# A change to a kernel

A Trainium2 kernel in Tile. Each change is traced through the code before it is run; then its result is given, and at the end why.

## The inputs

From the reference program:

~~~python
D_MODEL = 1024
BATCH = 1
SEQ = 512
DEPTH = 1
DEC_BATCH = 1
DEC_SEQ = 64
PAST_LEN = 1024
CHUNK = 64
EPS = 1e-6
D_FF = 4096
SSD_HEADS = 16
SSD_HEAD_DIM = 64
SSD_WIDTH = SSD_HEADS * SSD_HEAD_DIM
SSD_GROUPS = 4
SSD_STATE = 128
SSD_CONV = 4
SSD_CONV_DIM = SSD_WIDTH + 2 * SSD_GROUPS * SSD_STATE
ATT_HEADS = 8
ATT_HEAD_DIM = 64
ATT_WIDTH = ATT_HEADS * ATT_HEAD_DIM
ATT_LEFT_CHUNKS = 8
ATT_PAST = ATT_LEFT_CHUNKS * CHUNK
REL_CLIP = 128
MLSTM_HEADS = 4
MLSTM_HEAD_DIM = 128
MLSTM_WIDTH = MLSTM_HEADS * MLSTM_HEAD_DIM
IN_SIZES = (SSD_WIDTH, SSD_CONV_DIM, SSD_HEADS,
            ATT_WIDTH, ATT_WIDTH, ATT_WIDTH,
            MLSTM_WIDTH, MLSTM_WIDTH, MLSTM_WIDTH, MLSTM_WIDTH, MLSTM_HEADS, MLSTM_HEADS,
            3 * D_MODEL)
IN_DIM = sum(IN_SIZES)
kernel_name = "hybrid_streaming_ssd_band_mlstm_step"
~~~

The reference program's inputs, by name, type and shape:

~~~text
x_prompt: float32 [1, 512, 1024]
x_sample: float32 [1, 64, 1024]
cache_attn_k: float32 [1, 1, 512, 8, 64]
cache_attn_v: float32 [1, 1, 512, 8, 64]
state_ssd: float32 [1, 1, 16, 64, 128]
state_ssd_conv: float32 [1, 1, 3, 2048]
state_mlstm_c: float32 [1, 1, 4, 128, 128]
state_mlstm_n: float32 [1, 1, 4, 128]
state_mlstm_m: float32 [1, 1, 4]
norm_ffn1: float32 [1, 1024]
w_ffn1_in: float32 [1, 1024, 8192]
w_ffn1_out: float32 [1, 4096, 1024]
norm_mix: float32 [1, 1024]
w_in: float32 [1, 1024, 9752]
ssd_conv_w: float32 [1, 4, 2048]
ssd_conv_b: float32 [1, 2048]
ssd_dt_bias: float32 [1, 16]
ssd_a_log: float32 [1, 16]
ssd_d: float32 [1, 16]
ssd_norm: float32 [1, 1024]
attn_rel_bias: float32 [1, 257, 8]
mlstm_gate_bias: float32 [1, 8]
mlstm_norm: float32 [1, 512]
w_proj_ssd: float32 [1, 1024, 1024]
w_proj_attn: float32 [1, 512, 1024]
w_proj_mlstm: float32 [1, 512, 1024]
w_out: float32 [1, 1024, 1024]
norm_ffn2: float32 [1, 1024]
w_ffn2_in: float32 [1, 1024, 8192]
w_ffn2_out: float32 [1, 4096, 1024]
final_norm: float32 [1024]
~~~

## The kernel

This version passes the check below. Parts that the changes do not touch are left out, as marked.

~~~python
from collections import deque
from contextlib import ExitStack, contextmanager, nullcontext
from functools import partial
import numpy as np
import concourse.bass as bass
import concourse.tile as tile
from concourse import mybir
from concourse.masks import make_identity
F32 = mybir.dt.float32
F32R = mybir.dt.float32r
AF = mybir.ActivationFunctionType
ALU = mybir.AluOpType
AX = mybir.AxisListType
T = 576
TP = 512
HALVES = ((0, 256), (256, 320))
CH = [(0, 128), (128, 128), (256, 128), (384, 128), (512, 64)]
NB = 63
NS = 115
FH = 288
NPLAIN = 4
BUFS = {"g": 9, "t": 5, "P": 4, "Q": 2, "bias": 2}
FBUFS = {"P": 5, "g": 5, "s": 3}
WBUFS = {"wr": 5, "wx": 4, "wy": 2, "ph": 6, "pl": 6}
PBUFS = {"s": 2, "x": 2, "v": 1}
NWARM = 14
AHEAD = 5
EVAC = 300
NGATES = {10: 0, 11: 4}
STAY = (8, 9, 10, 11)
ORDER = [(c[0], int(c[1])) for c in "a0 a1 m0 s0 a2 a3 s1 m1 s2 m2 s3 m3".split()]
TC = {"schedule_with_timeline_sim": True}
C_G1, C_GM, C_GS, C_G2, C_GF = 0, 8, 16, 24, 32
C_D = 40
C_CW = 48
C_CB = 112
C_ML = 128
C_GB = 132
C_AL = 183
C_M0 = 134
C_CS = 135
C_N = 203
O_Z, O_X, O_B, O_C, O_DT = 0, 1024, 2048, 2560, 3072
O_AQ, O_AK, O_AV = 3088, 3600, 4112
O_MQ, O_MK, O_MV, O_MO, O_MI, O_MF = 4624, 5136, 5648, 6160, 6672, 6676
O_GS, O_GA, O_GM = 6680, 7704, 8728
class Rows(list):
    def __getitem__(self, at):
        p, k, t = at
        return super().__getitem__(k)[p, t]
class Hybrid:
    def __init__(self, ctx, tc, I, O):
        self.tc, self.nc, self.I, self.O = tc, tc.nc, I, O
        self.op = None
        self.stay = {}
        self.plan = []
        self.splan = []
        self.ahead = {}
        self.between = None
        self.b_i = 0
        self.behind = 0
        self.jobs, self.gap, self.side = deque(), 0, iter(())
        nc = self.nc
        self.const = ctx.enter_context(tc.tile_pool(name="const", bufs=1))
        self.dram = ctx.enter_context(tc.tile_pool(name="scr", bufs=1, space=bass.MemoryType.DRAM))
        c = self.const
        self.R1 = c.tile([128, 8, T], F32, name="R1")
        self.rs = c.tile([128, T], F32, name="rs")
        self.small = ctx.enter_context(tc.tile_pool(name="small", bufs=8, reuse_waits="tile"))
        self.wt = ctx.enter_context(tc.tile_pool(name="wt", bufs=1, reuse_waits="tile"))
        self.xs = self.dram.tile([128, 8, T], F32, name="xs")
        self.ys = [self.dram.tile([128, T], F32, name=f"ys{i}") for i in range(16)]
        self.gs = [self.dram.tile([128, T], F32, name=f"gs{i}") for i in range(24)]
        self.scr = self.dram.tile([24, T], F32, name="scr_rows")
    @contextmanager
    def pools(self, name, **which):
        with ExitStack() as s:
            for n, kw in which.items():
                kw = kw or {}
                setattr(self, n, s.enter_context(self.tc.tile_pool(name=name + n, bufs=1, reuse_waits="tile", **kw)))
            yield
    PS = dict(space=bass.MemoryType.PSUM)
    def operand_tiles(self, pool):
        TG, ops = {}, {}
        for group in ((self.T_X1,), (self.T_X4,), (self.T_X3, self.T_A11), (self.T_A22,), (self.T_A21, self.T_X2)):
            n = len(group)
            hl = [pool.tile([128, n, 4, FH], F32R, name=f"T{p}{n}{group[0]}") for p in "HL"]
            TG[group[0]] = hl
            for i, t in enumerate(group):
                ops[t] = [v[:, i, :, :] for v in hl]
        return TG, ops
    def pair_of(self, pool, shape, names):
        return [pool.tile(shape, F32R, name=n) for n in names]
    @contextmanager
    def ffn_phase(self, name):
        with self.wide(name), self.pools(name, tp=None, wp=None):
            self.mixer = False
            self.TG, self.T = self.operand_tiles(self.tp)
            self.hidden = ExitStack()
            self.hidden_tiles(name)
            yield
            self.hidden.close()
    @contextmanager
    def wide(self, name):
        with self.pools(name, acc=self.PS, psp=self.PS):
            self.pbufs = {"x": 2}
            self.banks, self.bank_i = 6, 0
            yield
    def hidden_tiles(self, name):
        self.hidden.close()
        self.hidden.enter_context(self.pools(name, yp=dict(side="right"), qp=dict(side="right")))
        self.sqp = self.qp, {"na": 1, "sq": 2}
        self.YH, self.YL = self.pair_of(self.yp, [128, 8, T], ("YH", "YL"))
    def t(self, tag, shape=(128, T)):
        pool = self.gp if tag == "g" else self.fp
        return pool.tile(list(shape), F32, name=tag, tag=tag, bufs=BUFS[tag])
    def P(self, shape=(128, T)):
        pool, bufs = (self.fp, BUFS["P"]) if self.mixer else (self.wp, FBUFS["P"])
        return pool.tile(list(shape), F32, name="P", tag="P", bufs=bufs)
    def Q(self, shape=(128, 5, 128)):
        return self.fp.tile(list(shape), F32, name="Q", tag="Q", bufs=BUFS["Q"])
    def unit(self, shape, tag, bufs):
        return self.fp.tile(list(shape), F32, name=tag, tag=tag, bufs=bufs)
    def b(self, step, r0):
        i = 2 + self.b_i % 2 * 3
        self.b_i += 1
        self.nc.scalar.dma_start(self.R1[:, i:i + 2, :], self.rows(r0, 128, step))
        return [self.R1[:, i + j, :] for j in range(3)]
    def bank(self):
        i = self.bank_i % self.banks
        self.bank_i += 1
        return self.acc.tile([128, 512], F32, name="acc", tag=f"acc{i}", bufs=1)
    def half_bank(self, i):
        return self.acc.tile([128, 512], F32, name="acc", tag=f"acc{i}", bufs=1)[:, :FH]
    def ps(self, tag):
        return self.psp.tile([128, 512], F32, name="ps_" + tag, tag=tag, bufs=self.pbufs[tag])
    def squares(self, tag):
        pool, bufs = self.sqp
        if pool is self.op:
            return self.op.tile([128, T], F32, name=bufs[tag], tag=bufs[tag], bufs=2)[:, :320]
        return pool.tile([128, 320], F32, name=tag, tag=tag, bufs=bufs[tag])
    def sm(self):
        return self.small.tile([128, 8], F32, name="sm", tag="sm")
    def setup(self):
        nc, c = self.nc, self.const
        self.cst = c.tile([128, C_N], F32, name="cst")
        self.ones = c.tile([128, 128], F32, name="ones")
        nc.gpsimd.memset(self.ones, 1.0)
        self.mhalf = c.tile([128, 1], F32, name="mhalf")
        nc.gpsimd.memset(self.mhalf, -0.5)
        nc.gpsimd.tensor_tensor(self.sm()[:, 0:2], self.ones[:, 0:2], self.mhalf.broadcast_to([128, 2]), op=ALU.pow)
        warm = self.ps("x")
        for _ in range(NWARM):
            nc.tensor.matmul(warm[:, :128], self.ones, self.ones, start=True, stop=True)
        self.ident = c.tile([128, 128], F32, name="ident")
        make_identity(nc, self.ident)
        self.mask = c.tile([128, 128], F32, name="mask")
        nc.gpsimd.affine_select(out=self.mask, in_=self.ones, compare_op=ALU.is_ge, fill=0.0,
                                base=0, pattern=[[1, 128]], channel_multiplier=-1)
        self.zero = c.tile([128, 3], F32, name="zero")
        nc.gpsimd.memset(self.zero, 0.0)
    def weights(self, desc):
        if desc in self.ahead:
            return self.ahead.pop(desc)
        i = len(self.plan)
        self.plan.append(desc)
        return [self.weight_half(i, c) for c in (0, 512)]
    def weight_half(self, i, c):
        w = self.ring("wr")
        self.wload = self.nc.sync.dma_start(w, self.I["wblk"][i][:, c:c + 512]).ins
        return self.parts(w)
    def ring(self, tag, dt=F32, shape=(128, 512)):
        pool = self.gp if tag == "wy" else self.wt
        return pool.tile(list(shape), dt, name=tag, tag=tag, bufs=WBUFS[tag])
    def parts(self, src):
        return self.split(src, self.ring("ph", F32R), self.ring("pl", F32R))
    def col(self, name, n0):
        return (name, 0, 1024, n0, 128), [(0, 128, 8)]
    def matmuls(self, ps, h, parts, c0, step, nk, xh, xl, k0, ks=None):
        nc = self.nc
        a, n = HALVES[h]
        for k in ks or range(nk):
            o = k * step + c0
            hi, lo = parts[o // 512]
            wsl = slice(o % 512, o % 512 + 128)
            for i, (wt, xx) in enumerate(((hi, xh), (hi, xl), (lo, xh))):
                last = nc.tensor.matmul(ps[:, :n], wt[:, wsl], xx[:, k0 + k, a:a + n],
                                        start=(k == 0 and i == 0), stop=(k == nk - 1 and i == 2))
        return last.ins
    def gemm(self, tiles, xh, xl, k0=0, half_major=False, order=(0, 1), between=None):
        if half_major:
            wt = {}
            for h in order:
                if h == order[0] and between:
                    a, n = HALVES[h]
                    made = []
                    for desc, outs in tiles:
                        wt[desc] = self.weights(desc)
                        made.append((wt[desc], self.bank(), outs[0][1]))
                    for group in (made[:2], made[2:]):
                        for k in range(8):
                            for parts, ps, _ in group:
                                last = self.matmuls(ps, h, parts, 0, 128, 8, xh, xl, k0, (k,))
                    with self.tc.issue_after(last):
                        between()
                    for _, ps, evac in made:
                        evac(h, ps[:, :n], slice(a, a + n))
                    continue
                for desc, outs in tiles:
                    if desc not in wt:
                        wt[desc] = self.weights(desc)
                    for c0, evac in outs:
                        a, n = HALVES[h]
                        ps = self.bank()
                        self.matmuls(ps, h, wt[desc], c0, desc[4], desc[2] // 128, xh, xl, k0)
                        evac(h, ps[:, :n], slice(a, a + n))
            return
        for desc, outs in tiles:
            wt = self.weights(desc)
            for c0, evac in outs:
                for h in range(2):
                    a, n = HALVES[h]
                    ps = self.bank()
                    self.matmuls(ps, h, wt, c0, desc[4], desc[2] // 128, xh, xl, k0)
                    evac(h, ps[:, :n], slice(a, a + n))
    def split(self, src, hi, lo):
        self.cast = self.nc.scalar.copy(hi, src).ins
        self.nc.vector.tensor_tensor(lo, src, hi.bitcast(F32), op=ALU.subtract)
        return hi, lo
    def sumsq(self, x, k, h, acc, first=None):
        nc = self.nc
        a, n = HALVES[h]
        if first is True or first is None and k == 0:
            nc.scalar.activation(acc[:, :n], x[:, k, a:a + n], AF.Square)
            return
        sq = self.squares("sq")
        nc.scalar.activation(sq[:, :n], x[:, k, a:a + n], AF.Square)
        nc.vector.tensor_tensor(acc[:, :n], acc[:, :n], sq[:, :n], op=ALU.add)
    def rsqrt(self, r, src, m, scale, eps=1e-6):
        nc = self.nc
        first = nc.vector.tensor_scalar(r[:, :m], src, scale, eps, op0=ALU.mult, op1=ALU.add)
        second = nc.gpsimd.tensor_tensor(r[:, :m], r[:, :m], self.mhalf.broadcast_to([128, m]), op=ALU.pow)
        return first.ins, second.ins
    def total(self, sqs, n, pt):
        for c in range((n + 127) // 128):
            L = min(128, n - c * 128)
            for i, sq in enumerate(sqs):
                last = self.nc.tensor.matmul(pt[:L, c:c + 1], sq[:, c * 128:c * 128 + L], self.ones[:, 0:1],
                                             start=(i == 0), stop=(i == len(sqs) - 1))
        return last.ins
    def spread(self, pt, n):
        nc = self.nc
        r = self.sm()
        m = n // 128
        first = self.rsqrt(r, pt[:, :m], m, 1.0 / 1024)
        if n % 128:
            nc.vector.tensor_scalar(r[:64, m:m + 1], pt[:64, m:m + 1], 1.0 / 1024, 1e-6, op0=ALU.mult, op1=ALU.add)
            nc.gpsimd.tensor_tensor(r[:64, m:m + 1], r[:64, m:m + 1], self.mhalf[:64], op=ALU.pow)
        ps = self.ps("x")
        self.turned_out(ps, r, n)
        return ps, first
    def turned_out(self, ps, r, n):
        for c in range((n + 127) // 128):
            L = min(128, n - c * 128)
            self.nc.tensor.matmul(ps[:, c * 128:c * 128 + L], r[:L, c:c + 1].broadcast_to([L, 128]),
                                  self.ident[:L, :L], start=True, stop=True)
    def scaled(self, x, g0, hi, lo, k, sl, tile=False):
        nc = self.nc
        g = self.cst[:, g0 + k:g0 + k + 1]
        x = x if tile else x[:, k, sl]
        first = nc.scalar.activation(hi[:, k, sl], x, AF.Copy, scale=g)
        nc.vector.scalar_tensor_tensor(lo[:, k, sl], x, g, hi[:, k, sl].bitcast(F32),
                                       op0=ALU.mult, op1=ALU.subtract)
        return first.ins
    def norm(self, x, g0, hi, lo):
        nc = self.nc
        with self.tc.high_priority(offset=1500):
            for h, (a, n) in enumerate(HALVES):
                sl = slice(a, a + n)
                acc = self.squares("na")
                for k in range(8):
                    self.scaled(x, g0, hi, lo, k, sl)
                    self.sumsq(x, k, h, acc)
                pt = self.ps("x")
                self.total([acc], n, pt)
                nc.scalar.copy(self.rs[:, sl], self.spread(pt, n)[0][:, :n])
    def norm_first(self, x, g0, hi, lo):
        nc, tc = self.nc, self.tc
        cut = [slice(a, a + n) for a, n in HALVES]
        def behind(*which):
            order = ExitStack()
            for i in which:
                order.enter_context(tc.issue_after(i))
            return order
        def squared(h):
            n = HALVES[h][1]
            acc = self.s0.tile([128, 320], F32, name="na0", tag="na0", bufs=2)[:, :n]
            for k in range(8):
                sq = self.s0.tile([128, 320], F32, name="sq0", tag="sq0", bufs=3)[:, :n] if k else acc
                nc.scalar.activation(sq, x[:, k, cut[h]], AF.Square)
                if k:
                    nc.vector.tensor_tensor(acc, acc, sq, op=ALU.add)
            return acc
        def finish():
            pt, r = self.ps("x"), self.sm()
            with tc.high_priority(offset=1500):
                for h, at in ((0, 0), (1, 2)):
                    self.total([acc[h]], HALVES[h][1], pt[:, at:])
                self.rsqrt(r, pt[:, :4], 4, 1.0 / 1024)
                nc.vector.tensor_scalar(r[:64, 4:5], pt[:64, 4:5], 1.0 / 1024, 1e-6, op0=ALU.mult, op1=ALU.add)
                nc.gpsimd.tensor_tensor(r[:64, 4:5], r[:64, 4:5], self.mhalf[:64], op=ALU.pow)
                for h, at in ((0, 0), (1, 2)):
                    ps = self.ps("x")
                    self.turned_out(ps, r[:, at:], HALVES[h][1])
                    nc.scalar.copy(self.rs[:, cut[h]], ps[:, :HALVES[h][1]])
        with behind(self.cast_first[0]):
            for k in range(8):
                scaled = self.scaled(x, g0, hi, lo, k, cut[0])
        with behind(scaled, self.cast_first[1]):
            acc = [squared(0)]
        for k in range(8):
            scaled = self.scaled(x, g0, hi, lo, k, cut[1])
        with behind(scaled):
            acc.append(squared(1))
        yield
        finish()
    def norm_out(self, x, g0, out):
        nc = self.nc
        with self.tc.high_priority(offset=1500):
            for h in (1, 0):
                a, n = HALVES[h]
                sl = slice(a, a + n)
                acc = self.squares("na")
                pt = self.ps("x")
                for k in range(8):
                    if h == 0 and k == 7:
                        sq = self.squares("sq")
                        nc.scalar.activation(sq[:, :n], x[:, k, sl], AF.Square)
                        self.total([acc, sq], n, pt)
                    else:
                        self.sumsq(x, k, h, acc)
                    nc.scalar.activation(x[:, k, sl], x[:, k, sl], AF.Copy, scale=self.cst[:, g0 + k:g0 + k + 1])
                if h:
                    self.total([acc], n, pt)
                    ps, _ = self.spread(pt, n)
                    rb = self.rs[:, :320]
                    nc.scalar.copy(rb, ps[:, :n])
                else:
                    r = self.sm()
                    self.rsqrt(r, pt[:, :2], 2, 1.0 / 1024)
        tr = [self.bank() for _ in range(4)]
        for k in range(8):
            for c in range(2):
                nc.tensor.transpose(tr[2 * c + k // 4][:, (k % 4) * 128:(k % 4 + 1) * 128],
                                    x[:, k, c * 128:(c + 1) * 128], self.ident)
        for i in range(4):
            o = self.ring("wr")
            if i % 2:
                nc.vector.tensor_scalar(o, tr[i], r[:, i // 2:i // 2 + 1], None, op0=ALU.mult)
            else:
                nc.scalar.activation(o, tr[i], AF.Copy, scale=r[:, i // 2:i // 2 + 1])
            eng = nc.sync if i % 2 else nc.scalar
            eng.dma_start(out[0][i // 2 * 128:(i // 2 + 1) * 128, i % 2 * 512:(i % 2 + 1) * 512], o)
        a, n = HALVES[1]
        sl = slice(a, a + n)
        for k in range(8):
            eng = nc.gpsimd if k % 2 else nc.vector
            eng.tensor_tensor(x[:, k, sl], x[:, k, sl], rb, op=ALU.mult)
            if k % 4 == 3:
                nc.sync.dma_start(out[1].rearrange("(k p) t -> p k t", p=128)[:, k - 3:k + 1, :], x[:, k - 3:k + 1, sl])
    def operands(self, x, g0, kk):
        nc = self.nc
        put = lambda src, t: self.split(src, *(v[:, :, kk, :] for v in self.TG[t]))
        buf = lambda tag: self.op.tile([128, 2, FH], F32, name=tag, tag=tag, bufs=2)
        b1, b2 = buf("xk"), buf("xk")
        for xk, k in ((b1, kk), (b2, kk + 4)):
            nc.vector.scalar_tensor_tensor(xk.rearrange("p h t -> p (h t)"), x[:, k, :],
                                           self.cst[:, g0 + k:g0 + k + 1], self.rs, op0=ALU.mult, op1=ALU.mult)
        put(b1[:, 0:1, :], self.T_X4)
        put(b2[:, 1:2, :], self.T_X1)
        d1 = buf("xd")
        nc.vector.tensor_tensor(d1, b1, b2[:, 1:2, :].broadcast_to([128, 2, FH]), op=ALU.subtract)
        put(d1, self.T_X3)
        d2 = buf("xd")
        nc.vector.tensor_tensor(d2[:, 0, :], b1[:, 1, :], b1[:, 0, :], op=ALU.subtract)
        nc.vector.tensor_tensor(d2[:, 1, :], b2[:, 0, :], b1[:, 0, :], op=ALU.subtract)
        put(d2, self.T_A21)
        d3 = buf("xd")[:, 0:1, :]
        nc.vector.tensor_tensor(d3, b2[:, 1:2, :], b2[:, 0:1, :], op=ALU.subtract)
        put(d3, self.T_A22)
    T_X3, T_A11, T_A21, T_X2, T_A22, T_X4, T_X1 = range(7)
    def fetch_sums(self, desc):
        nc = self.nc
        i = len(self.splan)
# ... lines 395 to 404 left out
        def add():
            with self.tc.issue_after(self.sums_after):
                nc.gpsimd.dma_start(x12, src[:, 1:3, :], accum_op=ALU.add)
        return {"x12": x12, "src": src}, add
    def fetch(self, raw):
        for q in (2, 3, 0) if self.mixer else (0, 2, 3):
            raw[q] = self.ring("wr")
            self.nc.sync.dma_start(raw[q], raw["src"][:, q, :])
    def operand(self, raw, t):
        x12 = raw["x12"]
        add = lambda o, one, two: self.nc.gpsimd.tensor_tensor(o, one, two, op=ALU.add)
# ... lines 416 to 425 left out
        return self.parts({self.T_X1: x12[:, 0, :], self.T_X2: x12[:, 1, :], self.T_X3: x3, self.T_X4: x4,
                           self.T_A11: raw[0], self.T_A22: raw[2], self.T_A21: raw[3]}[t])
    def stream(self, seq, order, banks):
        uses = [(n - d, t) for n in range(len(seq) + 1) for d, t in order if 0 <= n - d < len(seq)]
        raw, ops, st, begin = {}, {}, {}, {}
        def make(n, t):
            for m in range(n, min(n + 3, len(seq))):
                if m not in raw:
                    raw[m], begin[m] = self.fetch_sums(seq[m][0])
                if m in begin and (m < n + 2 or t == self.T_X3):
                    begin.pop(m)()
                if m < n + 2 and 0 not in raw[m]:
                    self.fetch(raw[m])
            ops[n, t] = self.operand(raw[n], t)
# ... lines 440 to 453 left out
    def pairs(self, seq):
        nc = self.nc
        order = ((0, self.T_X1), (0, self.T_A11), (1, self.T_A22), (0, self.T_X4), (0, self.T_X3), (1, self.T_X2),
                 (0, self.T_A21))
        H = (slice(0, FH), slice(FH, T))
        def tmp(ps, scale):
            o = self.gp.tile([128, FH], F32, name="uv", tag="uv", bufs=4)
            with self.tc.high_priority(offset=EVAC):
                nc.scalar.activation(o, ps, AF.Copy, scale=scale)
            return o
        def emit(ps, scale, other=None, op=None):
            def go(dst, a=0, b=FH, func=None):
                with self.tc.high_priority(offset=EVAC):
                    if other is None:
                        nc.scalar.activation(dst, ps[:, a:b], func or AF.Copy, scale=scale)
                        return
                    nc.vector.scalar_tensor_tensor(dst, ps[:, a:b], scale, other[:, a:b], op0=ALU.mult, op1=op)
                if func:
                    nc.scalar.activation(dst, dst, func)
            return go
# ... lines 474 to 495 left out
    def tick(self):
        next(self.side, None)
        if self.gap:
            self.gap -= 1
        while not self.gap and self.jobs:
            gap = next(self.jobs[0], None)
            if gap is None:
                self.jobs.popleft()
            else:
                self.gap = gap
    def drain(self):
        for _ in self.side:
            pass
        for job in self.jobs:
            for _ in job:
                pass
        self.jobs.clear()
    def plain(self, tiles, half_major=False):
        def evac(scale, put):
            def go(h, ps, sl):
                def emit(dst, a=0, b=None, func=None):
                    b = ps.shape[1] if b is None else b
                    self.nc.vector.scalar_tensor_tensor(dst, ps[:, a:b], scale, self.rs[:, sl.start + a:sl.start + b],
                                                        op0=ALU.mult, op1=ALU.mult)
                    if func:
                        self.nc.scalar.activation(dst, dst, func)
                put(h, sl, emit)
            return go
        self.gemm([((name, 0, 1024, c, 128), [(0, evac(scale, put))]) for (name, c), scale, put in tiles],
                  self.XH, self.XL, half_major=half_major)
    def product(self, ps, ops, moving, start):
        self.tick()
        hi, lo = ops
        th, tl = moving
        for kk in range(4):
            wsl = slice(kk * 128, (kk + 1) * 128)
            for i, (wt, xx) in enumerate(((hi, th), (hi, tl), (lo, th))):
                self.nc.tensor.matmul(ps, wt[:, wsl], xx[:, kk, :], start=(start and kk == 0 and i == 0),
                                      stop=(kk == 3 and i == 2), skip_group_check=True)
    def swiglu(self, done):
        nc = self.nc
        s = {}
        def on(t, ps):
            if t == self.T_X1:
                s["g"] = self.wp.tile([128, 2, FH], F32, name="g", tag="g", bufs=FBUFS["g"])
# ... lines 541 to 559 left out
    def residual(self, x, m, done):
        parts = {self.T_X1: (0, 1, 0.5), self.T_A11: (0, 1, 0.5), self.T_X3: (1, 1, -0.5), self.T_X4: (1, 0, 0.5),
                 self.T_A22: (1, 0, -0.5), self.T_A21: (1, 1, 0.5), self.T_X2: (0, 0, 0.5)}
        def on(t, ps):
            e, h, scale = parts[t]
            o = x[:, 2 * m + e, h * FH:(h + 1) * FH]
            self.nc.vector.scalar_tensor_tensor(o, ps, scale, o, op0=ALU.mult, op1=ALU.add)
            if t == self.T_X2 and done:
                done()
        return on
# ... lines 570 to 587 left out
    def hidden_parts(self, slot, g):
        self.split(g.rearrange("p h t -> p (h t)"), self.YH[:, slot, :], self.YL[:, slot, :])
        yield 1
    def ffn(self, x, g0, win, wout, name, last=(0, 1)):
        nc = self.nc
        rs = self.rs
        def evac_a(box):
            def go(h, ps, sl):
                s = self.op.tile([128, 320], F32, name="s", tag="s", bufs=FBUFS["s"])
                n = ps.shape[1]
                nc.vector.tensor_tensor(s[:, :n], ps, rs[:, sl], op=ALU.mult)
                nc.scalar.activation(s[:, :n], s[:, :n], AF.Silu)
                turn = nc.gpsimd.tensor_tensor(s[:, :n], s[:, :n], rs[:, sl], op=ALU.mult)
                if box is boxes[1]:
                    self.sums_after = turn.ins
                box[h] = s
            return go
        def evac_b(box):
            def go(h, ps, sl):
                n = ps.shape[1]
                if h == 0:
                    box["g"] = self.wp.tile([128, 2, FH], F32, name="g", tag="g", bufs=FBUFS["g"])
                g = box["g"].rearrange("p h t -> p (h t)")
                nc.vector.tensor_tensor(g[:, sl], ps, box[h][:, :n], op=ALU.mult)
            return go
        def evac_o(ot):
            def go(h, ps, sl):
                nc.vector.scalar_tensor_tensor(x[:, ot, sl], ps, 0.5, x[:, ot, sl], op0=ALU.mult, op1=ALU.add)
            return go
        def at(c, j):
            return (8 * c + (j if c == 3 else j % 2 * 4 + j // 2)) * 128
        boxes = [{} for _ in range(NPLAIN)]
        tiles = []
        for j, box in enumerate(boxes):
            tiles.append(((win, 0, 1024, at(0, j), 128), [(0, evac_a(box))]))
            tiles.append(((win, 0, 1024, 4096 + at(0, j), 128), [(0, evac_b(box))]))
        with self.pools(name, op=None):
            self.gemm(tiles[:3], self.YH, self.YL, half_major=True, between=self.between)
            self.between = None
            for k in range(4):
                self.operands(x, g0, k)
                self.gemm(tiles[3 + k:4 + k], self.YH, self.YL)
                if k == 1:
                    self.loads_after = self.wload
            self.gemm(tiles[7:], self.YH, self.YL)
        if name == "a":
            self.early_pool.close()
        def second_tiles():
            self.hidden.close()
            self.hidden.enter_context(self.pools(name, yp=dict(side="right")))
            _, self.T2 = self.operand_tiles(self.yp)
        second_tiles()
        got, free = {}, [True]
        def flush():
            if not free[0]:
                return
            for c, j in sorted(got):
                if c == 3:
                    self.jobs.append(self.hidden_parts(j, got.pop((c, j))))
                elif j % 2 == 0 and (c, j + 1) in got:
                    self.jobs.append(self.hidden_operands(j // 2, got.pop((c, j)), got.pop((c, j + 1))))
                    if j == 6:
                        free[0] = False
        def unit(c, j):
            def done(g):
                got[c, j] = g
                flush()
            return (win, 0, 4096 + at(c, j), at(c, j)), self.T, self.swiglu(done)
        def out(c, m):
            def done():
                free[0] = True
                if c == 2:
                    self.hidden_tiles(name)
                flush()
            return (wout, 1024 * c, 256 * m, 256 * m + 128), self.T2, self.residual(x, m, done if m == 3 else None)
        for j, box in enumerate(boxes):
            got[0, j] = box["g"]
        flush()
        seq = [unit(0, j) for j in range(NPLAIN, 8)]
        for c in range(1, 4):
            seq += [unit(c, j) for j in range(2)] + [out(c - 1, m) for m in range(4)] + [unit(c, j) for j in range(2, 8)]
        order = ((0, self.T_X1), (1, self.T_A22), (0, self.T_A11), (1, self.T_A21), (0, self.T_X3), (1, self.T_X2),
                 (0, self.T_X4))
        self.stream(seq, order, lambda n: {self.T_X1: n % 3, self.T_A11: 3, self.T_X4: 4 + n % 2})
        self.drain()
        for i in (6, 7):
            tiles = [((wout, i * 512, 512, j * 256, 256), [(0, evac_o(2 * j)), (128, evac_o(2 * j + 1))])
                     for j in range(4)]
            n = 1 if i == 7 else 4
            self.gemm(tiles[:n], self.YH, self.YL, k0=(i % 2) * 4)
            self.gemm(tiles[n:], self.YH, self.YL, k0=(i % 2) * 4, half_major=True, order=last)
    def gates(self, pre):
# ... lines 680 to 683 left out
        ps = self.ps("x")
# ... lines 685 to 689 left out
        S = X[:, :, 0:20]
# ... lines 691 to 712 left out
        ps = self.ps("x")
# ... lines 714 to 720 left out
        ps, ps2 = self.ps("x"), self.ps("s")
# ... lines 722 to 729 left out
        ms = self.small.tile([128, 8], F32, name="ms", tag="ms", bufs=1)
# ... lines 731 to 746 left out
        mo = self.small.tile([128, 2], F32, name="mo", tag="mo", bufs=1)
# ... lines 748 to 753 left out
        ps = self.ps("x")
# ... lines 755 to 758 left out
    def rows(self, r0, n, step=0):
        return bass.AP(self.scr.tensor, self.scr.offset + r0 * T, [[0, n]] + [[step * T, 2]] * bool(step) + [[1, T]])
    def attn_gemm(self, i):
        nc = self.nc
        out, count = {}, {}
        def put(then):
            def go(h, sl, emit):
                if then not in out:
                    out[then] = self.t("g")
                emit(out[then][:, sl])
                count[then] = count.get(then, 0) + 1
                if count[then] == 2 and then != "q":
                    nc.sync.dma_start(self.O[then][i * 128:(i + 1) * 128, :], out[then])
            return go
        tiles = [(("w_in", O_AQ + i * 128), 0.125, put("q")),
                 (("w_in", O_AK + i * 128), 1.0, put("k")), (("w_in", O_AV + i * 128), 1.0, put("v"))]
        return tiles, out
    def tok_major(self, src, dst, c0=0, s0=512):
        nc = self.nc
        ps = self.ps("x")
        for c in range(4):
            nc.tensor.transpose(ps[:, c * 128:(c + 1) * 128], src[:, c * 128:(c + 1) * 128], self.ident)
        with self.tc.high_priority(offset=EVAC):
            nc.scalar.copy(dst[:, 0:4, c0:c0 + 128], ps.rearrange("p (c f) -> p c f", f=128))
        ps2 = self.ps("x")
        nc.tensor.transpose(ps2[0:64, 0:128], src[:, s0:s0 + 64], self.ident)
        with self.tc.high_priority(offset=EVAC):
            nc.vector.tensor_copy(dst[0:64, 4, c0:c0 + 128], ps2[0:64, 0:128])
    def attn(self, i, t):
        nc = self.nc
        q, kT, vT = t["q"], t["k"], t["v"]
        H = (slice(0, 64), slice(64, 128))
# ... lines 791 to 806 left out
        y = self.t("t")
        def scaled(P, nk, total):
            r = self.sm()
            nc.vector.reciprocal(r[:, 0:1], total)
            nc.scalar.activation(P[:, :nk], P[:, :nk], AF.Copy, scale=r[:, 0:1])
        def turned(P, nk):
            PT = self.Q()
            for k0 in range(0, nk, 512):
                pt = self.ps("x")
                n = min(512, nk - k0)
                L = min(n, 128)
# ... lines 818 to 859 left out
        for c in range(4):
            PT = [turned(P, 128 * (c + 1)) for P in Ps]
# ... lines 862 to 870 left out
        PT = turned(Ps[0], 576)
# ... lines 872 to 883 left out
        def put(key, func=None):
            def go(hf, sl, emit):
                if key not in out:
                    out[key] = self.t("g")
                emit(out[key][:, sl], func=func)
            return go
        tiles = [(("w_in", off + h * 128), sc, put(d, f))
                 for off, d, sc, f in ((O_MK, "k", 128 ** -0.5, None), (O_MV, "v", 1.0, None), (O_MQ, "q", 1.0, None),
                                       (O_MO, "o", 0.5, AF.Tanh))]
        return tiles, out
    def ml(self, h, t):
        nc = self.nc
        q, k, v, o = t["q"], t["k"], t["v"], t["o"]
        nmB, eiB, _ = self.b(4, 16 + h)
# ... lines 898 to 907 left out
        D = self.P()
# ... lines 909 to 930 left out
        C = None
        for c, (a, n) in enumerate(CH):
            if c == 4:
                C = C0
# ... lines 935 to 949 left out
            C = C2
# ... lines 951 to 1013 left out
        def zed(j, col):
            return ("w_in", col), 1.0, lambda h, sl, emit: emit(self.R1[:, j, sl])
        tiles = [conv("B", 8 + g, O_B + g * 128), conv("C", 12 + g, O_C + g * 128),
                 conv("x0", 2 * g, O_X + g * 256), conv("x1", 2 * g + 1, O_X + g * 256 + 128),
                 zed(0, O_Z + g * 256), zed(1, O_Z + g * 256 + 128)]
        return tiles, out
    def ssd(self, g, t):
# ... lines 1021 to 1028 left out
        last = nc.scalar.activation(self.R1[:, 0, :], self.R1[:, 0, :], AF.Silu)
# ... lines 1030 to 1036 left out
        ps = self.ps("s")
# ... lines 1038 to 1042 left out
        ps = self.ps("s")
# ... lines 1044 to 1049 left out
        for j in range(2):
# ... lines 1051 to 1114 left out
            D = self.cst[:, C_D + 2 * g + j:C_D + 2 * g + j + 1]
# ... lines 1116 to 1132 left out
            R = self.R1[:, j, :]
# ... lines 1134 to 1148 left out
    def ssd_norm(self):
        self.nc.sync.dma_start(self.O["co"], self.co)
        yield 2
        for (a, n), acc in zip(HALVES, self.ss):
            pt = self.ps("x")
            self.total([acc], n, pt)
            yield 1
            self.nc.scalar.copy(self.rs[:, a:a + n], self.spread(pt, n)[0][:, :n])
            yield 1
    def merge_gates(self, i):
        nc = self.nc
        def put(n):
            box = []
            def go(h, sl, emit):
                if not box:
                    box.append(self.t("g"))
                emit(box[0][:, sl], func=AF.Tanh)
                box.append(h)
                if n in STAY:
                    self.stay[n] = box[0]
                elif len(box) == 3:
                    nc.sync.dma_start(self.gs[n], box[0])
            return go
        return [(("w_in", O_GS + n * 128), 0.5, put(n)) for n in (2 * i, 2 * i + 1)]
    def merge(self):
        nc, tc = self.nc, self.tc
        def rows():
            return [Rows(self.mp.tile([128, T], F32R, name=f"Y{v}", tag=f"{v}{i}", bufs=1) for i in range(8)) for v in "HL"]
        ys = [self.mp.tile([128, T], F32, name="y", tag="y", bufs=4) for _ in range(4)]
        YH, YL = rows()
        merged = self.mp.tile([128, 8, T], F32, name="merged")
        ZH, ZL = [Rows(self.xp.tile([128, T], F32R, name=f"Z{v}{i}") for i in range(8)) for v in "HL"]
        def load(src):
            y = ys.pop() if ys else self.mp.tile([128, T], F32, name="y", tag="y", bufs=4)
            nc.gpsimd.dma_start(y, src)
            return y
        gates = deque((8 * b + n) for b in (1, 2, 0) for n in range(8))
        loaded = deque()
        def fill(n):
            while gates and len(loaded) < n:
                i = gates.popleft()
                if i in STAY:
                    y = self.stay[i]
                else:
                    y = self.t("g")
                    self.last = nc.gpsimd.dma_start(y, self.gs[i]).ins
                loaded.append((i, y))
        def put(n, branch):
            box = {}
            def go(h, ps, sl):
                if not box:
                    i, box["t"] = loaded.popleft()
                    assert i == 8 * branch + n
                    fill(5)
                t = box["t"][:, sl]
                o = merged[:, n, sl] if branch == 1 else t
                nc.vector.scalar_tensor_tensor(o, t, 1.0, ps, op0=ALU.add, op1=ALU.mult)
                if branch != 1:
                    nc.gpsimd.tensor_tensor(merged[:, n, sl], merged[:, n, sl], t, op=ALU.add)
            return go
        def heads(*which):
            for i in which:
                y = self.early[i] if i < 4 else load(self.ys[i])
                if i < 4:
                    self.split(y, YH[:, i, :], YL[:, i, :])
                else:
                    self.scaled(y, C_ML - 4, YH, YL, i, slice(0, T), tile=True)
        def half(branch, which):
            w = ("w_proj_attn", "w_proj_mlstm")[branch - 1]
            for m in which:
                self.gemm([((w, 0, 512, m * 256, 256), [(e * 128, put(2 * m + e, branch)) for e in range(2)])],
                          YH, YL, k0=4 * branch - 4)
        def ssd(which):
            for k in which:
                y = load(self.ys[8 + k])
                nc.vector.scalar_tensor_tensor(y, y, self.cst[:, C_GS + k:C_GS + k + 1], self.rs,
                                               op0=ALU.mult, op1=ALU.mult)
                self.split(y, ZH[:, k, :], ZL[:, k, :])
        with tc.high_priority(offset=1500):
# ... lines 1228 to 1238 left out
        tiles = [(("w_proj_ssd", 0, 1024, n * 128, 128), [(0, put(n, 0))]) for n in range(8)]
        self.gemm(tiles[:4], ZH, ZL)
        with tc.issue_after(self.last):
            for k in range(0, 8, 2):
                nc.gpsimd.dma_start(self.R1[:, k:k + 2, :], self.xs[:, k:k + 2, :])
        self.gemm(tiles[4:5], ZH, ZL)
        self.gemm(tiles[5:], ZH, ZL, half_major=True)
        XH, XL = rows()
        for a, n in HALVES:
            for k in range(8):
                sl = slice(a, a + n)
                self.split(merged[:, k, sl], XH[:, k, sl], XL[:, k, sl])
        def res(n):
            def go(h, ps, sl):
                nc.vector.scalar_tensor_tensor(self.R1[:, n, sl], ps, 0.5, self.R1[:, n, sl], op0=ALU.mult, op1=ALU.add)
            return go
        tiles = [(("w_out", 0, 1024, n * 128, 128), [(0, res(n))]) for n in range(8)]
        self.gemm(tiles[:3], XH, XL, half_major=True)
        self.gemm(tiles[3:5], XH, XL)
        self.gemm(tiles[5:], XH, XL, half_major=True)
    def run(self):
        nc, tc = self.nc, self.tc
        x = self.R1
        with self.ffn_phase("a"):
# ... lines 1263 to 1267 left out
            self.plan += first[:2]
            parts = {}
            nc.sync.dma_start(self.cst, self.I["cst"])
            parts[0, 0] = self.weight_half(0, 0)
            self.cast_first = [self.cast]
            for k in range(0, 8, 2):
                eng = nc.sync if k == 2 else nc.scalar
                eng.dma_start(x[:, k:k + 2, 0:256], xin[:, k:k + 2, 0:256])
            for i, c in ((1, 0), (0, 512), (1, 512)):
                parts[i, c] = self.weight_half(i, c)
            self.cast_first.append(self.cast)
            nc.scalar.activation(self.sm(), self.ones[:, 0:8], AF.Silu)
            for i in range(2):
                self.ahead[first[i]] = [parts[i, c] for c in (0, 512)]
            self.ahead[first[2]] = self.weights(first[2])
            for k in range(0, 8, 4):
                nc.sync.dma_start(x[:, k:k + 4, 256:576], xin[:, k:k + 4, 256:576])
            steps = self.norm_first(x, C_G1, self.YH, self.YL)
            next(steps)
            self.between = lambda: next(steps, None)
            self.ffn(x, C_G1, "w_ffn1_in", "w_ffn1_out", "a")
            for a, n in HALVES:
                for k in range(0, 8, 2):
                    nc.sync.dma_start(self.xs[:, k:k + 2, a:a + n], x[:, k:k + 2, a:a + n])
        self.mixer = True
        with self.pools("m", gp=dict(side="right")):
            with self.pools("m", tp=None):
                self.TG, self.T = self.operand_tiles(self.tp)
                self.co = self.gp.tile([128, 16, 6], F32, name="co")
                self.TM = self.gp.tile([128, 5, 128], F32, name="TM")
# ... lines 1298 to 1302 left out
        with self.ffn_phase("c"):
            self.norm(x, C_G2, self.YH, self.YL)
            self.ffn(x, C_G2, "w_ffn2_in", "w_ffn2_out", "c", last=(1, 0))
            self.norm_out(x, C_GF, (self.O["y0"], self.O["y1"]))
        assert (len(self.plan), len(self.splan)) == (NB, NS), (len(self.plan), len(self.splan))
    def branches(self, x):
# ... lines 1309 to 1311 left out
        with self.wide("m0"), self.pools("m0", xp=None, op=None):
# ... lines 1313 to 1315 left out
            tiles = [t for u in ORDER[:2] for t in got[u][0]]
            self.plain(tiles[:3], half_major=True)
            for n, t in enumerate(tiles[3:]):
                self.operands(x, C_GM, n)
                self.plain([t])
            self.operands(x, C_GM, 3)
            pre = self.R1[:, 0, :]
            def put_gate(h, sl, emit):
                emit(pre[:, sl])
                nc.vector.tensor_scalar(pre[:, sl], pre[:, sl], self.cst[:, C_GB:C_GB + 1], None, op0=ALU.add)
            self.plain([(("gate", 0), 1.0, put_gate)])
        with self.pools("m", acc=self.PS, psp=self.PS, fp=None):
            self.pbufs = PBUFS
            self.sqp = self.fp, {"sq": 2}
            na = self.fp.tile([128, T], F32, name="sumsq")
            self.ss = [na[:, a:a + n] for a, n in HALVES]
            def queue(n):
                self.jobs.append(units[ORDER[n][0]][1](ORDER[n][1], got[ORDER[n]][1]))
                if n == len(ORDER) - 1:
                    self.jobs.append(self.ssd_norm())
            queue(0)
            queue(1)
# ... lines 1338 to 1352 left out
_INS = {"xT": (1024, T), "wblk": (NB, 128, 1024), "sblk": (NS, 128, 2048), "cst": (128, C_N), "bias": (128, 8, 256), "ckT": (512, 512),
        "cv": (512, 512), "s0": (128, 1024), "mc0": (4, 128, 129)}
_OUTS = {"y0": (256, 1024), "y1": (1024, T - 256), "k": (512, T), "v": (512, T), "s": (2, 128, 1024), "co": (128, 16, 6),
         "c": (2, 4, 128, 129), "m": (4, 2)}
def build(tc, I, O):
    with ExitStack() as ctx:
        k = Hybrid(ctx, tc, I, O)
        k.run()
    return k.plan, k.splan
# ... lines 1362 to 1375 left out
    for i, (n, r0, nr, c0, ncol) in enumerate(plan):
# ... lines 1377 to 1407 left out
def unpack(r):
    y1, k, v = (np.ascontiguousarray(r[n].T) for n in ("y1", "k", "v"))
    y = np.concatenate([r["y0"], y1], axis=0)
    res = [y[:TP].reshape(1, TP, 1024), y[TP:].reshape(1, 64, 1024)]
    for i, sl in enumerate((slice(0, TP), slice(TP, T))):
        n = sl.stop - sl.start
        res += [k[sl].reshape(1, 1, n, 8, 64), v[sl].reshape(1, 1, n, 8, 64),
                r["s"][i].T.reshape(1, 1, 16, 64, 128),
                r["co"][:, :, 3 * i:3 * i + 3].transpose(2, 1, 0).reshape(1, 1, 3, 2048),
                r["c"][i, :, :, :128].reshape(1, 1, 4, 128, 128), r["c"][i, :, :, 128].reshape(1, 1, 4, 128),
                r["m"][:, i].reshape(1, 1, 4)]
    return tuple(np.ascontiguousarray(x) for x in res)
def kernel(**inputs):
    import concourse.bacc as bacc
    from concourse.bass_utils import run_bass_kernel_spmd
    nc = bacc.Bacc("TRN2", target_bir_lowering=False, num_devices=1, dynamic_dma_scratch_size=8192)
    I = {k: nc.dram_tensor("in_" + k, s, F32, kind="ExternalInput").ap() for k, s in _INS.items()}
    O = {k: nc.dram_tensor("out_" + k, s, F32, kind="ExternalOutput").ap() for k, s in _OUTS.items()}
    with tile.TileContext(nc, **TC) as tc:
        plan = build(tc, I, O)
    arrays = {"in_" + k: v for k, v in pack(plan, inputs).items()}
    r = run_bass_kernel_spmd(nc, [arrays], core_ids=[0]).results[0]
    return unpack({k: r["out_" + k] for k in _OUTS})
~~~

## The check

Each version is built for the chip and then run in the instruction-level simulator with its race detector on. The run must end, and the outputs must be finite and agree with the reference within bounds. A version can fail by a data race, a semaphore race, a deadlock, NaN or inf, wrong values, a read of memory that it has not written, or a refusal by the build. The simulator fills memory that was never written with NaN and refuses most reads of bytes that still belong to an earlier tile. Tile gives a tile its slot at its first write; tiles of one tag take their slots in the order in which the code first writes them, while other ready work may be reordered; a deadlock over slots is found when the kernel is built.

## Change 1, to the kernel above

~~~diff
--- before.py
+++ after.py
@@ -56,7 +56,7 @@
         self.plan = []
         self.splan = []
         self.ahead = {}
-        self.between = None
+        self.steps = None
         self.b_i = 0
         self.behind = 0
         self.jobs, self.gap, self.side = deque(), 0, iter(())
@@ -187,25 +187,32 @@
                 last = nc.tensor.matmul(ps[:, :n], wt[:, wsl], xx[:, k0 + k, a:a + n],
                                         start=(k == 0 and i == 0), stop=(k == nk - 1 and i == 2))
         return last.ins
-    def gemm(self, tiles, xh, xl, k0=0, half_major=False, order=(0, 1), between=None):
+    def gemm_first(self, tiles, xh, xl, steps):
+        made = [(self.weights(desc), outs[0][1]) for desc, outs in tiles]
+        left = []
+        for group in (made[:2], made[2:]):
+            banks = [self.bank() for _ in group]
+            for k in range(8):
+                for (wt, _), ps in zip(group, banks):
+                    self.matmuls(ps, 0, wt, 0, 128, 8, xh, xl, 0, (k,))
+            left += [(evac, 0, ps) for (_, evac), ps in zip(group, banks)]
+        for i, (wt, evac) in enumerate(made):
+            ps = self.bank()
+            left.append((evac, 1, ps))
+            for ks in (range(4), range(4, 8)):
+                last = self.matmuls(ps, 1, wt, 0, 128, 8, xh, xl, 0, ks)
+                if ks.start == 0:
+                    with self.tc.issue_after(last):
+                        next(steps, None)
+            if i:
+                for evac, h, ps in left:
+                    a, n = HALVES[h]
+                    evac(h, ps[:, :n], slice(a, a + n))
+                left = []
+    def gemm(self, tiles, xh, xl, k0=0, half_major=False, order=(0, 1)):
         if half_major:
             wt = {}
             for h in order:
-                if h == order[0] and between:
-                    a, n = HALVES[h]
-                    made = []
-                    for desc, outs in tiles:
-                        wt[desc] = self.weights(desc)
-                        made.append((wt[desc], self.bank(), outs[0][1]))
-                    for group in (made[:2], made[2:]):
-                        for k in range(8):
-                            for parts, ps, _ in group:
-                                last = self.matmuls(ps, h, parts, 0, 128, 8, xh, xl, k0, (k,))
-                    with self.tc.issue_after(last):
-                        between()
-                    for _, ps, evac in made:
-                        evac(h, ps[:, :n], slice(a, a + n))
-                    continue
                 for desc, outs in tiles:
                     if desc not in wt:
                         wt[desc] = self.weights(desc)
@@ -301,18 +308,6 @@
                 if k:
                     nc.vector.tensor_tensor(acc, acc, sq, op=ALU.add)
             return acc
-        def finish():
-            pt, r = self.ps("x"), self.sm()
-            with tc.high_priority(offset=1500):
-                for h, at in ((0, 0), (1, 2)):
-                    self.total([acc[h]], HALVES[h][1], pt[:, at:])
-                self.rsqrt(r, pt[:, :4], 4, 1.0 / 1024)
-                nc.vector.tensor_scalar(r[:64, 4:5], pt[:64, 4:5], 1.0 / 1024, 1e-6, op0=ALU.mult, op1=ALU.add)
-                nc.gpsimd.tensor_tensor(r[:64, 4:5], r[:64, 4:5], self.mhalf[:64], op=ALU.pow)
-                for h, at in ((0, 0), (1, 2)):
-                    ps = self.ps("x")
-                    self.turned_out(ps, r[:, at:], HALVES[h][1])
-                    nc.scalar.copy(self.rs[:, cut[h]], ps[:, :HALVES[h][1]])
         with behind(self.cast_first[0]):
             for k in range(8):
                 scaled = self.scaled(x, g0, hi, lo, k, cut[0])
@@ -323,7 +318,20 @@
         with behind(scaled):
             acc.append(squared(1))
         yield
-        finish()
+        pt, r = self.ps("x"), self.sm()
+        with tc.high_priority(offset=1500):
+            for h, at in ((0, 0), (1, 2)):
+                self.total([acc[h]], HALVES[h][1], pt[:, at:])
+            self.rsqrt(r, pt[:, :4], 4, 1.0 / 1024)
+            nc.vector.tensor_scalar(r[:64, 4:5], pt[:64, 4:5], 1.0 / 1024, 1e-6, op0=ALU.mult, op1=ALU.add)
+            nc.gpsimd.tensor_tensor(r[:64, 4:5], r[:64, 4:5], self.mhalf[:64], op=ALU.pow)
+        yield
+        with tc.high_priority(offset=1500):
+            for h, at in ((0, 0), (1, 2)):
+                ps = self.ps("x")
+                self.turned_out(ps, r[:, at:], HALVES[h][1])
+                nc.scalar.copy(self.rs[:, cut[h]], ps[:, :HALVES[h][1]])
+        yield
     def norm_out(self, x, g0, out):
         nc = self.nc
         with self.tc.high_priority(offset=1500):
@@ -622,8 +630,11 @@
             tiles.append(((win, 0, 1024, at(0, j), 128), [(0, evac_a(box))]))
             tiles.append(((win, 0, 1024, 4096 + at(0, j), 128), [(0, evac_b(box))]))
         with self.pools(name, op=None):
-            self.gemm(tiles[:3], self.YH, self.YL, half_major=True, between=self.between)
-            self.between = None
+            if self.steps:
+                self.gemm_first(tiles[:3], self.YH, self.YL, self.steps)
+                self.steps = None
+            else:
+                self.gemm(tiles[:3], self.YH, self.YL, half_major=True)
             for k in range(4):
                 self.operands(x, g0, k)
                 self.gemm(tiles[3 + k:4 + k], self.YH, self.YL)
@@ -1282,9 +1293,8 @@
             self.ahead[first[2]] = self.weights(first[2])
             for k in range(0, 8, 4):
                 nc.sync.dma_start(x[:, k:k + 4, 256:576], xin[:, k:k + 4, 256:576])
-            steps = self.norm_first(x, C_G1, self.YH, self.YL)
-            next(steps)
-            self.between = lambda: next(steps, None)
+            self.steps = self.norm_first(x, C_G1, self.YH, self.YL)
+            next(self.steps)
             self.ffn(x, C_G1, "w_ffn1_in", "w_ffn1_out", "a")
             for a, n in HALVES:
                 for k in range(0, 8, 2):
~~~

### Trace

1. The diff, in its order.
   - `__init__`: `self.between` becomes `self.steps`, initially None.
   - `gemm_first` is new. It handles three tiles, calls `self.bank()` six times (tags `acc0`..`acc5`), uses the weight parts from `weights`, and consumes `steps`.
   - `gemm` loses its `between` argument and that branch.
   - `norm_first`: `finish()` is inlined and split by yields. The first part covers `pt`, `r`, totals and rsqrt; the second covers `turned_out` and the copies into `self.rs`.
   - `ffn`: it calls `gemm_first` if `self.steps` is set, else plain `gemm(..., half_major=True)`.
   - `run`: the generator is stored in `self.steps` and advanced once.

2. Does each `next` land on the right part? `next(self.steps)` in `run` emits the scaled operands and squares for both halves, up to the first yield. In `gemm_first`, i=0 after `range(4)` emits the totals and rsqrt. i=1 after `range(4)` emits `turned_out` and the `self.rs` copies. i=2 finds the generator past its last yield, and `next(steps, None)` returns None. All `behind(...)` and `high_priority` blocks close before each yield, so no context crosses a suspension. The `issue_after` block at i=2 is empty; it simply traces no instruction to hang an edge on.

3. Is `self.rs` written before its first read in program order? Evacuations are held in `left`. At i=0 `if i:` is false, so nothing is evacuated. At i=1 the inner `ks` loop finishes first, and its `ks.start == 0` trip traces both `nc.scalar.copy(self.rs[:, cut[h]], ...)`. Only then does `for evac, h, ps in left` run, and its `rs[:, sl]` reads follow columns 0:256 and 256:576 being written. Tile sees a RAW dependency, so this closes.

4. Evacuation order and the "s" slots. After the two groups `left` holds (a0,h0), (b0,h0), (a1,h0). i=0 appends (a0,h1) and i=1 appends (b0,h1). Five entries run, then i=2 adds (a1,h1).
   - `evac_a` creates `s` for a0h0, a1h0, a0h1 and a1h1: four tiles over `FBUFS["s"]` = 3. The fourth needs the slot of a0h0, whose last reader is b0h0, traced second. It frees without needing the fourth.
   - b0h0 creates `box["g"]` and reads `box[0]`, written just before; b0h1 reads `box[1]`, written by the entry before it.
   - `sums_after` is still set last by a1h1, a gpsimd instruction.

5. Does rebinding `evac` inside the loop corrupt a pair? The outer tuple (wt, evac) is unpacked anew each trip, and `left.append((evac, 1, ps))` precedes the inner loop. `h`, `ps` and `a, n` are likewise set before use. Widths: bank columns :256 with slice 0:256 for h=0, :320 with 256:576 for h=1. These agree with what `matmuls` wrote.

6. Banks. `wide` sets `self.banks, self.bank_i = 6, 0`. Group one takes two banks, group two takes one, and the h1 tiles take three: six consecutive indices modulo 6, all different. No tile of this function has to wait for an evacuation from the same function. That matters because evacuation of the first five waits on `rs`, which waits on PE work behind h1 matmuls. With six distinct tags, the i=0 and i=1 matmuls that the `issue_after` edges name need no evacuated bank, so no cycle appears. The seventh `bank()` comes in the later `gemm` for tiles[3], after all evacuations are traced.

7. Is the split accumulation valid? h1 runs k=0..3 then k=4..7 on one `ps`. `start` is true only at k=0,i=0 and `stop` only at k=7,i=2. In the group loop, banks alternate per k: two groups open at once, but in different banks. The totals interposed after k=3 write `pt` in the `x` tag, a different bank. The Trainium skill's PSUM page says a first matmul clears bits only in the bank holding its output, so the partial sum in the h1 bank keeps its bits. The `ks or range(nk)` test sees nonempty ranges, so `range(4,8)` is kept.

8. The `x` tiles: `pbufs = {"x": 2}`. `pt` takes one, the first `ps` the other, and the second `ps` needs `pt` gone. `pt` is read by the rsqrt `tensor_scalar` and the `[:64, 4:5]` `tensor_scalar`, both traced in the earlier part and both needed for `r` anyway. No reader of `pt` waits for the second `ps`. Total PSUM is 6 + 2 banks, unchanged.

9. Is every byte of `r` and `pt` that is read written? h0 total writes columns 0,1; h1 at offset 2 writes 2,3 in full and column 4 on 64 partitions. rsqrt covers :4, the extra pair covers `[:64, 4:5]`. `turned_out` with at=2 reads `r[:128,2]`, `r[:128,3]`, `r[:64,4]`, filling 320 columns. The generator's locals keep `r` and `acc` alive across the yields. `r` is one of eight `sm` slots and nothing printed between allocates another.

10. Could the `issue_after` edges form a cycle? The totals depend on `acc`, made on ACT and DVE from `x`, and are placed behind tile 0 h1 k=3. That matmul needs weights and YH/YL columns 256:576. Those come from `scaled(..., cut[1])`, and none needs `rs`. `turned_out` is behind tile 1 h1 k=3, with the same needs. Priority 1500 only reorders ready work; the edges point forward. Closed.

11. Weights. `made` pops or makes three descriptors first, as the old branch did. Six halves fill the six `ph` and six `pl` slots. tiles[3] weights are requested after `gemm_first`, when every reader of the old parts is traced; tile 0's parts free at its h1 end, independent of later weights.

12. Moved lifetimes: `acc` lives in `self.s0`, whose opening lies in unprinted lines of `run`. The totals are traced inside the `op` pool block, before `self.early_pool.close()`, so still within the stretch where the old `finish()` ran. `self.operands` reads `self.rs` after `gemm_first`. Phase "c" has `self.steps = None`, takes the ordinary `half_major` path, and `norm` has written `rs`.

13. Leftovers: no printed line uses `between` or `finish` after the change. A generator is truthy, so phase "a" takes the new path. New operands are the old ones and are legal on their engines.

14. Weighing: no fault found. The riskiest new access is the delayed evacuation reading `self.rs` while banks stay full; `if i:` together with six distinct `acc` tags closes it. What remains is an unprinted user of the removed name or a scheduler surprise. The forecast is a pass.

Verdict before the run: it passes the check (chance of passing: 93 in 100).

### Result

The version passed the check.

## Why change 1 passed

A near version read memory that it had not written, or went out of bounds:

~~~text
RuntimeError: Attempt to read data for sbuf tensor rs_61 (id: 7) accessed memory that's uninitialized
~~~

From that version to this one (the hunks that bear on the fault; 3 others are left out):

~~~diff
--- before.py
+++ after.py
@@ -188,21 +188,30 @@
                                         start=(k == 0 and i == 0), stop=(k == nk - 1 and i == 2))
         return last.ins
-    def gemm(self, tiles, xh, xl, k0=0, half_major=False, order=(0, 1), between=None):
+    def gemm_first(self, tiles, xh, xl, steps):
+        made = [(self.weights(desc), outs[0][1]) for desc, outs in tiles]
+        left = []
+        for group in (made[:2], made[2:]):
+            banks = [self.bank() for _ in group]
+            for k in range(8):
+                for (wt, _), ps in zip(group, banks):
+                    self.matmuls(ps, 0, wt, 0, 128, 8, xh, xl, 0, (k,))
+            left += [(evac, 0, ps) for (_, evac), ps in zip(group, banks)]
+        for i, (wt, evac) in enumerate(made):
+            ps = self.bank()
+            left.append((evac, 1, ps))
+            for ks in (range(4), range(4, 8)):
+                last = self.matmuls(ps, 1, wt, 0, 128, 8, xh, xl, 0, ks)
+                if ks.start == 0:
+                    with self.tc.issue_after(last):
+                        next(steps, None)
+            if i:
+                for evac, h, ps in left:
+                    a, n = HALVES[h]
+                    evac(h, ps[:, :n], slice(a, a + n))
+                left = []
+    def gemm(self, tiles, xh, xl, k0=0, half_major=False, order=(0, 1)):
         if half_major:
             wt = {}
             for h in order:
-                if h == order[0] and between:
-                    a, n = HALVES[h]
-                    made = []
-                    for desc, outs in tiles:
-                        wt[desc] = self.weights(desc)
-                        made.append((wt[desc], self.bank(), outs[0][1]))
-                    for group in (made[:2], made[2:]):
-                        for k in range(8):
-                            for parts, ps, _ in group:
-                                last = self.matmuls(ps, h, parts, 0, 128, 8, xh, xl, k0, (k,))
-                    for _, ps, evac in made:
-                        evac(h, ps[:, :n], slice(a, a + n))
-                    continue
                 for desc, outs in tiles:
                     if desc not in wt:
@@ -211,9 +220,5 @@
                         a, n = HALVES[h]
                         ps = self.bank()
-                        for ks in (range(4), range(4, 8)) if between else (None,):
-                            last = self.matmuls(ps, h, wt[desc], c0, desc[4], desc[2] // 128, xh, xl, k0, ks)
-                            if between and ks.start == 0:
-                                with self.tc.issue_after(last):
-                                    between()
+                        self.matmuls(ps, h, wt[desc], c0, desc[4], desc[2] // 128, xh, xl, k0)
                         evac(h, ps[:, :n], slice(a, a + n))
             return
~~~

The place most exposed is the first read of `self.rs` in phase "a". `evac_a` and `evac_b` are traced per bank, and `evac_a` reads `rs[:, sl]`, which only the generator's last part writes, through `nc.scalar.copy(self.rs[:, cut[h]], ...)`.

In `gemm_first` the evacuations are collected in `left`. At i=0, `if i:` is false; at i=1 both `ks` trips run first, so the second `next(steps, None)` has traced both copies before any `evac` is called. Tile then sees each read after its write. Six `bank()` calls over six tags let five results wait.

The near version called `evac(h, ps[:, :n], slice(a, a + n))` for half 0 straight after the group matmuls, while its `between()` calls came only in the half 1 loop. The half 0 evacuation therefore read `rs` with no write traced before it, so no dependency could hold it back. Its message names `rs_61` as uninitialized, which fits; that the reader is `evac_a` of half 0 is likely, since the message names no instruction. The deciding rule comes from the code and the message: a read traced before its write gets no wait on that write.

On a chip. No chip run of this version is shown, and a pass in the simulator leaves that open.

The trace in hindsight. Step 3 decided it, with step 6 for the banks: evacuation starts only after the second `next`, and six distinct tags hold the delayed results. The near version's message confirms that step 3's order is what matters. The recounted numbers stand: six banks, five entries then one, four `s` tiles over 3 slots, six weight halves in six `ph` and `pl` slots.

Step 9 says `r` takes one of eight `sm` slots and "nothing printed between allocates another"; that is true of the lines after `r`, so it stands. Step 12 rests on left-out lines for `self.s0` and `early_pool`; the pass settles that doubt for the simulator, and the unprinted-user doubt of step 14.

To carry over. When a change splits a producer into steps interleaved with matmuls, check that every consumer is emitted in the code after the step that writes its operand, and that enough banks exist to hold the delayed results.
